# Two-layer conditioned trunk: gated FFNs, gated delta-rule heads and ALiBi attention

A Trainium2 kernel in Tile, and a series of changes to it. Each change is traced through the code, then its result is given.

The kernel keeps the activations transposed in eight `h` tiles and runs, per layer, an FFN, a mixer and a second FFN, with norms modulated by vectors computed from `c`. The FFN and mixer weights are listed in `units`; `w_load` brings them in on the SP queue, `halves` splits them (all but the narrow `T_BA` units) into a rounded part and a remainder on ScalarE and VectorE, and TensorE multiplies them in three passes per product. Most FFN weights are taken as pairs: `w_sums` forms four combinations on GpSimd, and `dense_pair` obtains four block products from seven multiplications. Nearly all working tiles share the 84 slots of tag `big`; `raws`, `sums` and `splits` hold weights loaded, combined and split ahead of use. Dependences between tile accesses give the semaphore waits, and slots of one tag are taken in the order in which the code first writes the tiles.

## The inputs

The reference program's inputs, by name, type and shape:

~~~text
x: float32 [1, 512, 1024]
c: float32 [1, 1024]
ada_w: float32 [2, 1024, 9216]
ada_b: float32 [2, 9216]
ln_ffn1: float32 [2, 1024]
ln_mix: float32 [2, 1024]
ln_ffn2: float32 [2, 1024]
ffn1_wg: float32 [2, 1024, 2816]
ffn1_wu: float32 [2, 1024, 2816]
ffn1_wd: float32 [2, 2816, 1024]
w_in: float32 [2, 1024, 8464]
conv_w: float32 [2, 4, 3072]
a_log: float32 [2, 8]
dt_bias: float32 [2, 8]
dn_norm: float32 [2, 128]
w_a: float32 [2, 1024, 1024]
w_b: float32 [2, 768, 1024]
w_o: float32 [2, 1024, 1024]
ffn2_wg: float32 [2, 1024, 2816]
ffn2_wu: float32 [2, 1024, 2816]
ffn2_wd: float32 [2, 2816, 1024]
final_norm: float32 [1024]
~~~

## The kernel

This version passes the check below. Parts that the changes do not touch are left out, as marked.

~~~python
import math
from contextlib import ExitStack
import concourse.bass as bass
import concourse.tile as tile
from concourse import mybir
from concourse._compat import with_exitstack
F32 = mybir.dt.float32
F32R = mybir.dt.float32r
I32 = mybir.dt.int32
AF = mybir.ActivationFunctionType
OP = mybir.AluOpType
AX = mybir.AxisListType
PSUM = bass.MemoryType.PSUM
DRAM = bass.MemoryType.DRAM
L = 2
D = 1024
S = 512
NF = 8
FF = 22
NT = 4
DH = 8
EPS = 1e-6
JOIN = (2, 1, 1, 1, 1, 1, 1, 0)
TAIL = 4
LAT, MARGIN = 150, 200
SUMS, SPREAD = 24, 54
NBIG = 84
AHEAD = 1.75
CHUNKS = ((0, 6), (6, 12), (12, 16), (16, 22))
T_BA = -1
T_DA = 32
T_GA = 50
T_GB = 58
MIX = ([("head", i) for i in range(4)] + [("pair", 0), ("pair", 1), ("head", 4), ("pair", 2), ("head", 5),
                                          ("pair", 3), ("head", 6), ("pair", 4), ("head", 7), ("pair", 5)])
def ffn_order(first):
    seq = [("gu", i) for i in range(first)]
    nxt = first
    for ci, (lo, hi) in enumerate(CHUNKS):
        while nxt < min(hi + 1, FF):
            seq.append(("pair", nxt))
            nxt += 2
        seq.append(("down", ci))
    return seq
def first_gu(l, f):
    return 4 if (l, f) == (0, 0) else 2
@with_exitstack
def trunk(ctx: ExitStack, tc: tile.TileContext, x, c, ada_w, ada_b, ln, w_gu, w_dn, w_in, w_ba, conv_w,
# ... lines 49 to 51 left out
    const = ctx.enter_context(tc.tile_pool(name="const", bufs=1))
    wp = ctx.enter_context(tc.tile_pool(name="wp", bufs=1))
    bigp = ctx.enter_context(tc.tile_pool(name="bigp", bufs=NBIG))
    dnp = ctx.enter_context(tc.tile_pool(name="dnp", bufs=1))
    sp = ctx.enter_context(tc.tile_pool(name="sp", bufs=2))
    psp = ctx.enter_context(tc.tile_pool(name="psp", bufs=8, space=PSUM))
    drp = ctx.enter_context(tc.tile_pool(name="drp", bufs=2, space=DRAM))
    uid = [0]
    def nm(s):
        uid[0] += 1
        return f"{s}_{uid[0]}"
    def big(s, shape=(128, 512), dt=F32):
        return bigp.tile(list(shape), dt, name=nm(s), tag="big")
    def bank(s, shape=(128, 512)):
        return psp.tile(list(shape), F32, name=nm(s), tag="ps")
    def small(s, shape, dt=F32, bufs=2):
        return sp.tile(list(shape), dt, name=nm(s), tag=s, bufs=bufs)
    clock, ready = {"S": 0.0, "D": 0.0}, {}
    est = {"mark": 0.0}
    PRICE = {"V": (66, 1.042), "A": (93, 0.83), "P": (150, 2.1)}
    class Engine:
        def __init__(self, key, engine):
            self.key, self.engine = key, engine
            clock[key] = 0.0
        def __getattr__(self, op):
            fn = getattr(self.engine, op)
            if op == "dma_start":
                return fn
            def issue(*args, **kw):
                out = kw["out"] if "out" in kw else args[0]
                ins = [v for v in [*args[1:], *(v for n_, v in kw.items() if n_ not in ("out", "accum_out"))]
                       if hasattr(v, "tensor")]
                t = max([clock[self.key]] + [ready.get(v.tensor.name, 0.0) + LAT for v in ins])
                if self.key == "T":
                    rate = 1 if any(v.dtype == F32R for v in ins) else 2 if op == "transpose" else 4
                    t += rate * out.free_size() / 2.4
                else:
                    base, rate = PRICE[self.key]
                    if self.key == "A":
                        base += 93 * sum(hasattr(kw.get(n_), "tensor") for n_ in ("scale", "bias", "accum_out"))
                    t += base + rate * max([v.free_size() for v in ins] + [out.free_size()])
                clock[self.key] = t
                for o_ in (out, kw.get("accum_out")):
                    if o_ is not None:
                        ready[o_.tensor.name] = t
                est["mark"] = max(est["mark"], t)
                return fn(*args, **kw)
            return issue
    V, A, P, T = (Engine(k_, e_) for k_, e_ in zip("VAPT", (nc.vector, nc.scalar, nc.gpsimd, nc.tensor)))
    def load(out, in_):
        clock["S"] = max(clock["S"], clock["T"], ready.get(in_.tensor.name, 0.0) + LAT) + 475
        clock["D"] = max(clock["D"], clock["S"] + 650) + 4 * math.prod(out.shape) / 360
        ready[out.tensor.name] = clock["D"] + 500
        est["mark"] = max(est["mark"], clock["D"] + 500)
        nc.sync.dma_start(out=out, in_=in_)
    cm = const.tile([128, 4, 128], F32, name="cm")
    triu, after, ident, onesm = (cm[:, i, :] for i in range(4))
    caT = [None, None]
    h = [big("h") for k in range(NF)]
    sel = const.tile([128, 16], F32, name="sel")
    after_r = const.tile([128, 128], F32R, name="after_r")
    lnt = const.tile([128, 3 * L, NF], F32, name="lnt")
    fin = const.tile([128, NF], F32, name="fin")
    adab = const.tile([128, L, 72], F32, name="adab")
    mod = const.tile([128, L, 72], F32, name="mod")
    acc2 = const.tile([128, L, 72, 2], F32, name="acc2")
    cw = const.tile([128, L, 24, 4], F32, name="cw")
    dnn = const.tile([128, L], F32, name="dnn")
    alog = const.tile([128, L, DH], F32, name="alog")
    dtb = const.tile([128, L, DH], F32, name="dtb")
    for k in range(NF):
        nc.sync.dma_start(out=h[k], in_=x[k])
    nc.sync.dma_start(out=cm[:, 2:, :], in_=cmask[:, 2:, :])
    def c_load():
        for i in range(2):
            caT[i] = big("ca")
            nc.sync.dma_start(out=caT[i], in_=bass.AP(tensor=c.tensor, offset=c.offset + 512 * i,
                                                      ap=[[0, 128], [1, 512]]))
    def c_silu():
        for i in range(2):
            t = big("ct")
            A.activation(out=t, in_=caT[i], func=AF.Tanh, scale=0.5)
            V.scalar_tensor_tensor(out=caT[i], in0=t, scalar=1.0, in1=caT[i], op0=OP.add, op1=OP.mult)
    c_load()
    lanes = {"post": [], "dn0": [], "dn1": [], "at": []}
    def step(lane):
        q = lanes[lane]
        i = 0
        while i < len(q):
            if q[i][1] <= clock["T"]:
                est["mark"] = 0.0
                try:
                    y = next(q[i][0])
                    if type(y) is list:
                        q[i][1] = max([ready.get(v.tensor.name, 0.0) for v in y] + [0.0]) + MARGIN
                    elif y is False:
                        q[i][1] = 0.0
                    else:
                        q[i][1] = est["mark"] + MARGIN
                except StopIteration:
                    q.pop(i)
                    continue
            if lane != "post":
                return
            i += 1
    def run(lane, gen):
        lanes[lane].append([gen, 0.0])
    def tick():
        for n in lanes:
            step(n)
        ada_tick()
    def drain(*names):
        while any(lanes[n] for n in names):
            t = clock["T"]
            for n in lanes:
                step(n)
            if clock["T"] == t:
                clock["T"] += 100
    units = []
    for l in range(L):
        for f in range(2):
            if f == 1:
                units.append((("in", l, T_BA), w_ba[l], 8))
                for kind, i in MIX:
                    for j in ((8, 0, 16) if kind == "head" else (T_DA, T_DA + 6, T_DA + 12)):
                        units.append((("in", l, j + i), w_in[l, j + i], 8))
                for o in range(8):
                    units.append((("in", l, T_GB + o), w_in[l, T_GB + o], 8))
                for o in range(8):
                    units.append((("b", l, o), w_b[l, o], 6))
                for o in range(8):
                    units.append((("in", l, 24 + o), w_in[l, 24 + o], 8))
                for o in range(8):
                    units.append((("in", l, T_GA + o), w_in[l, T_GA + o], 8))
                for o in range(8):
                    units.append((("a", l, o), w_a[l, o], 8))
                for o in range(8):
                    units.append((("o", l, o), w_o[l, o], 8))
            for kind, i in ffn_order(first_gu(l, f)):
                if kind == "gu":
                    for gu in range(2):
                        units.append((("gu", l, f, i, gu), w_gu[l, f, i, gu], 8))
                elif kind == "pair":
                    for gu in range(2):
                        for j in (i, i + 1):
                            units.append((("pair", l, f, j, gu), w_gu[l, f, j, gu], 8))
                else:
                    lo, hi = CHUNKS[i]
                    for o in range(8):
                        units.append((("dn", l, f, i, o),
                                      w_dn[l, f, o][:, lo * 128:hi * 128], hi - lo))
    jobs = []
    for n, u in enumerate(units):
        if u[0][0] != "pair":
            jobs.append((n, None))
        elif u[0][3] % 2 == 0:
            jobs += [(n, j) for j in range(7)]
    st = {"load": 0, "split": 0, "use": 0, "ahead": 3, "lead": 0, "raw": 4}
    raws, splits, sums = {}, {}, {}
    def w_load():
        n = st["load"]
        if n >= len(units):
            return
        key, src, nk = units[n]
        narrow = key[0] == "in" and key[2] == T_BA
        src = src.rearrange("p (k c) -> p k c", k=nk)
        if narrow:
            raws[n] = wp.tile([128, nk, 32], F32, name=nm("wb"), tag="wb", bufs=1)
            load(out=raws[n], in_=src)
        else:
            raws[n] = []
            for k0 in range(0, nk, 4):
                m = min(4, nk - k0)
                raws[n].append(big("wr", (128, m, 128)))
                load(out=raws[n][-1], in_=src[:, k0:k0 + m])
        st["load"] += 1
    def weight(job):
        return 4 if job[1] is None else 1
    def halves(r):
        wh, wl = big("wh", (128, r.shape[1], 128), F32R), big("wl", (128, r.shape[1], 128), F32R)
        A.activation(out=wh, in_=r, func=AF.Copy)
        V.tensor_tensor(out=wl, in0=r, in1=wh.bitcast(F32), op=OP.subtract)
        return wh, wl
    def w_sums(n):
        while st["load"] <= n + 1:
            w_load()
        (a11, a12), (a21, a22) = (raws[i] for i in (n, n + 1))
        s1, s2, s3, s4 = (big(f"ws{i}", (128, 4, 128)) for i in range(4))
        P.tensor_tensor(out=s1, in0=a21, in1=a22, op=OP.add)
        P.tensor_tensor(out=s2, in0=s1, in1=a11, op=OP.subtract)
        P.tensor_tensor(out=s3, in0=a11, in1=a21, op=OP.subtract)
        P.tensor_tensor(out=s4, in0=a12, in1=s2, op=OP.subtract)
        sums[n] = [s1, s2, s3, s4]
    def w_split(load=True):
        n, j = jobs[st["split"]]
        st["split"] += 1
        st["lead"] += weight((n, j))
        while st["load"] <= n:
            w_load()
        for n_, j_ in jobs[st["split"]:st["split"] + 4]:
            if j_ == 0 and n_ not in sums:
                w_sums(n_)
        if j is not None:
            if n not in sums:
                w_sums(n)
            s = sums[n]
            src = (raws[n][0], s[0], s[1], raws[n][1], s[2], s[3], raws[n + 1][1])[j]
            wh, wl = halves(src)
            splits[n, j] = [(wh[:, k, :], wl[:, k, :]) for k in range(4)]
            if j == 6:
                raws.pop(n), raws.pop(n + 1), sums.pop(n)
                w_fill()
            return
        nk = units[n][2]
        r = raws.pop(n)
        if units[n][0][0] == "in" and units[n][0][2] == T_BA:
            splits[n, None] = r
            w_fill()
            return
        parts = [halves(x) for x in r]
        splits[n, None] = [(parts[k // 4][0][:, k % 4, :], parts[k // 4][1][:, k % 4, :]) for k in range(nk)]
        if load:
            w_fill()
    def w_fill():
        while len(raws) < st["raw"] and st["load"] < len(units):
            w_load()
    def w_ahead(lead):
        while st["split"] < len(jobs) and st["lead"] < lead:
            w_split()
    def w_get(key, ahead=None, part=None):
        job = jobs[st["use"]]
        ahead = st["ahead"] if ahead is None else ahead
        assert units[job[0]][0] == key and job[1] == part, (units[job[0]][0], key, job, part)
        while st["split"] <= st["use"]:
            if ahead < 0:
                break
            w_split()
        st["use"] += 1
        st["lead"] -= weight(job)
        w_ahead(4 * ahead)
        return splits.pop(job)
    Q = 3
    def mm_list(lst, q=Q):
        for i, (ps, lhsT, rhs, start, stop) in enumerate(lst):
            T.matmul(ps, lhsT=lhsT, rhs=rhs, start=start, stop=stop, skip_group_check=q != Q)
            if i % q == q - 1:
                tick()
    def passes(w, xs, ks, sl=slice(0, S)):
        return ([(w[k][0], xs[k][0][:, sl]) for k in ks] + [(w[k][1], xs[k][0][:, sl]) for k in ks]
                + [(w[k][0], xs[k][1][:, sl]) for k in ks])
    def dense(key, xs):
        w = w_get(key)
        ps = bank("mm")
        lst = passes(w, xs, range(len(xs)))
        mm_list([(ps, a, b, i == 0, i == len(lst) - 1) for i, (a, b) in enumerate(lst)])
        return ps
    def dense_pair(keys, us, ts):
        X, Y, Z = bank("mX"), bank("mY"), bank("mZ")
        c1, c2 = big("c1"), big("c2")
        lo, hi = HALF
        def b(k0, sl):
            return [(us[k][0][:, sl], us[k][1][:, sl]) for k in range(k0, k0 + 4)]
        def copy(out, ps):
            A.activation(out=out, in_=ps[:, lo], func=AF.Copy)
        def add(out, ps):
            V.tensor_tensor(out=out, in0=ps[:, lo], in1=out, op=OP.add)
        for j, (ps, x, first, fn, out) in enumerate((
                (X, b(0, lo), True, copy, c1[:, lo]), (Z, ts[0], True, copy, c2[:, hi]),
                (X, ts[1], False, copy, c1[:, hi]), (Y, b(4, lo), True, add, c1[:, lo]),
                (X, ts[2], False, add, c2[:, hi]), (Z, b(4, hi), False, add, c1[:, hi]),
                (X, ts[3], False, copy, c2[:, lo]))):
            w = w_get(keys[0], part=j)
            lst = passes(w, x, range(4), lo)
            mm_list([(ps[:, lo], a_, b_, first and i == 0, i == len(lst) - 1)
                     for i, (a_, b_) in enumerate(lst)], 2 * Q)
            fn(out, ps)
        return c1, c2
    def dense_late(keys, xs):
        ws = [w_get(k_) for k_ in keys]
        pss = [bank("mm") for _ in keys]
        n = len(xs) - 1
        for w, ps in zip(ws, pss):
            lst = passes(w, xs, range(n))
            mm_list([(ps, a, b, i == 0, False) for i, (a, b) in enumerate(lst)])
        for w, ps in zip(ws, pss):
            lst = passes(w, xs, [n])
            mm_list([(ps, a, b, False, i == 2) for i, (a, b) in enumerate(lst)])
        return pss
    ada_seq = []
    for l in range(L):
        cols = []
# ... lines 343 to 345 left out
        for g in (3, 6):
            for k in range(8):
                cols += [8 * (g + 1) + k, 8 * g + k]
            cols += list(range(8 * (g + 2), 8 * (g + 3)))
        ada_seq += [(l, c_, i) for c_ in cols for i in range(2)]
    ada = {"pos": 0, "load": 0, "cnt": 0, "rate": 0.0, "stop": len(ada_seq)}
    ada_raw = {}
    NADA = 4
    def ada_load():
        n = ada["load"]
        if n < len(ada_seq):
            l, col, i = ada_seq[n]
            r = big("ad")
            load(out=r, in_=ada_w[l, col][:, 512 * i:512 * i + 512])
            ada_raw[n] = r
            ada["load"] += 1
    def ada_step(split=False):
        n = ada["pos"]
        while ada["load"] < min(n + (NADA if ada["rate"] > 0 else 1), ada["stop"]):
# ... lines 365 to 375 left out
    def ada_tick():
        if ada["rate"] <= 0 or ada["pos"] >= ada["stop"]:
            return
        ada["cnt"] += ada["rate"]
        while ada["cnt"] >= 1 and ada["pos"] < ada["stop"]:
            ada["cnt"] -= 1
            ada_step()
# ... lines 383 to 415 left out
    def rsqrt_small(E, v, n, s):
        for y in rsqrt_ops(E, v, n, s):
            pass
        return y
    nacc = {}
    HALF = [slice(0, 256), slice(256, 512)]
# ... lines 422 to 426 left out
        def add():
            if k:
                V.tensor_tensor(out=nacc["t"][:, sl], in0=nacc["t"][:, sl], in1=sq[:, sl], op=OP.add)
        return add
    def norm_acc(k, adds):
        adds.append(norm_sq(k))
        if len(adds) > 1:
            adds.pop(0)()
    class Norm:
        def __init__(self, t0, n):
            self.t0, self.n, self.acc = t0, n, nacc["t"]
        def sums(self):
            self.ps = bank("ns")
            self.b = self.ps[:, :128 * self.n] if self.n < NT else bank("nb")
# ... lines 441 to 446 left out
        def newton(self):
            v = small("nv", [128, self.n])
            V.tensor_scalar(out=v, in0=self.src, scalar1=1.0 / D, scalar2=EPS, op0=OP.mult, op1=OP.add)
            yield
            it = rsqrt_ops(V, v, self.n, "nr")
            for y in it:
                self.r = y
                yield
        def spread(self):
            for i in range(self.n):
                T.matmul(self.b[:, 128 * i:128 * i + 128], lhsT=self.r[:, i:i + 1].to_broadcast([128, 128]),
                         rhs=ident, start=True, stop=True)
    def gains(l, i):
        sh, sc = ada_need(l, 3 * i), ada_need(l, 3 * i + 1)
        G = small("G", [128, NF], bufs=4)
        V.scalar_tensor_tensor(out=G, in0=sc, scalar=1.0, in1=lnt[:, 3 * l + i, :], op0=OP.add, op1=OP.mult)
        return G, sh
# ... lines 464 to 469 left out
        def low():
            V.tensor_tensor(out=u[1][:, sl], in0=y, in1=u[0][:, sl].bitcast(F32), op=OP.subtract)
        return y, low
    def halves_sums(ys):
        lo, hi = HALF
        h12 = dnp.tile([128, 4, 2, 256], F32R, name=nm("th"), tag="MT")
        l12 = dnp.tile([128, 4, 2, 256], F32R, name=nm("tl"), tag="W")
        h34 = [dnp.tile([128, 2, 2, 256], F32R, name=nm("th"), tag=t_) for t_ in ("bt", "R")]
        ts = [[None] * 4 for _ in range(4)]
        for k in range(4):
            E = (P, V)[k % 2]
            a, b = big("ta", (128, 2, 256)), big("tb", (128, 2, 256))
            y0, y1 = ys[k], ys[k + 4]
            E.tensor_tensor(out=a[:, 0, :], in0=y0[:, hi], in1=y0[:, lo], op=OP.subtract)
            E.tensor_tensor(out=a[:, 1, :], in0=y1[:, hi], in1=a[:, 0, :], op=OP.subtract)
            E.tensor_tensor(out=b[:, 0, :], in0=y1[:, hi], in1=y0[:, hi], op=OP.subtract)
            E.tensor_tensor(out=b[:, 1, :], in0=y1[:, lo], in1=a[:, 1, :], op=OP.subtract)
            l34 = big("tl", (128, 2, 256), F32R)
            for q, (t, th, tl) in enumerate(((a, h12[:, k], l12[:, k]), (b, h34[k // 2][:, k % 2], l34))):
                A.activation(out=th, in_=t, func=AF.Copy)
                V.tensor_tensor(out=tl, in0=t, in1=th.bitcast(F32), op=OP.subtract)
                for i in range(2):
                    ts[2 * q + i][k] = (th[:, i, :], tl[:, i, :])
        return ts
    def pull(gen, n=1):
        for _ in range(n):
            next(gen, None)
    def tail(keys, xs, gt, nxt, Gs, adds):
# ... lines 498 to 502 left out
        def mms(j, hf):
            lst = passes(ws[j], xs, range(nk), HALF[hf])
            return [(pss[j][:, HALF[hf]], a, b, i == 0, i == len(lst) - 1) for i, (a, b) in enumerate(lst)]
        def upd(j, hf):
            o, sl = o0 + j, HALF[hf]
            V.scalar_tensor_tensor(out=h[o][:, sl], in0=pss[j][:, sl], scalar=gt[:, o:o + 1], in1=h[o][:, sl],
                                   op0=OP.mult, op1=OP.add)
            return norm_sq(o, sl)
# ... lines 511 to 520 left out
        def to(pos):
            nonlocal at
            mm_list(rest[at:pos])
            at = pos
# ... lines 525 to 535 left out
        def scaled(E, k, hf):
            z = zs[4 * hf + k // 2][:, k % 2, :]
            if E is A:
                A.activation(out=z, in_=h[k][:, HALF[hf]], func=AF.Copy, scale=fin[:, k:k + 1])
            else:
                E.tensor_scalar(out=z, in0=h[k][:, HALF[hf]], scalar1=fin[:, k:k + 1], scalar2=None, op0=OP.mult)
        def result(k, b, hf):
            z = zs[4 * hf + k // 2]
            V.tensor_tensor(out=z, in0=z, in1=b[:, None, :].to_broadcast([128, 2, 256]), op=OP.mult)
            nc.sync.dma_start(out=out[k:k + 2, :, HALF[hf]].rearrange("k p s -> p k s"), in_=z)
# ... lines 546 to 577 left out
        def first(k, hf):
            for w, p, thin in zip(nws, pn, narrow):
                if thin:
                    for j in range(k - 3, k + 1) if k % 4 == 3 else ():
                        c = slice(32 * (j % 4), 32 * (j % 4) + 32)
                        T.matmul(p[c, HALF[hf]], lhsT=w[:, j, :], rhs=ys.pop(j),
                                 start=j < 4, stop=j >= 4)
                else:
                    for part in range(2):
                        T.matmul(p[:, HALF[hf]], lhsT=w[k][part], rhs=us[k][0][:, HALF[hf]],
                                 start=k == 0 and part == 0, stop=False)
        def late(hf):
            return [(p[:, HALF[hf]], w[k][0], us[k][1][:, HALF[hf]], False, k == NF - 1)
                    for w, p, thin in zip(nws, pn, narrow) if not thin for k in range(NF)]
        def uo(k, hf):
            ys[k], low = u_ops(k, us[k], HALF[hf], (n0, n1)[hf].b, G[:, k:k + 1], sh[:, k:k + 1], yt[k])
            return low
        g1 = n1.newton()
        low = None
        for k in range(NF):
            nlow = uo(k, 0)
            if k == 1:
                adds.append(upd(TAIL - 1, 1))
                adds.pop(0)()
            if k == 2:
                adds.pop(0)()
            if k >= 4:
                pull(g1)
# ... lines 606 to 609 left out
            if k == 2:
                n1.sums()
            if k >= 4:
                pull(g1)
        low()
        pull(g1, 20)
        lt = late(0)
        mm_list(lt[:8])
        n1.spread()
        low = None
        for k in range(NF):
            nlow = uo(k, 1)
            if low:
                low()
            low = nlow
            mm_list(lt[8 + 3 * k:11 + 3 * k])
        low()
        w_ahead(12 if any(narrow) else 4)
        ts = None if any(narrow) else halves_sums(yt)
        for k in range(NF):
            first(k, 1)
        mm_list(late(1))
        return us, pn, ts
    def start(l, keys):
        n = len(keys)
        for t_, s_ in ((adab, ada_b), (lnt, ln)):
            nc.sync.dma_start(out=t_, in_=s_)
        def loads(k):
            if k < NF:
                ada_load()
                ada_load()
                for _ in range(JOIN[k]):
                    w_load()
                ada_load()
                ada_load()
# ... lines 645 to 652 left out
        for k in (2, 4, 1, 5, 6, 7):
            V.tensor_tensor(out=sqs[0], in0=sqs[0], in1=sqs[k], op=OP.add)
        c_silu()
        nm_ = Norm(0, NT)
        nm_.sums()
        pull(nm_.newton(), 20)
        nm_.spread()
        one = small("one", [128, NF], bufs=1)
        V.tensor_scalar(out=one, in0=adab[:, l, 8:16], scalar1=1.0, scalar2=None, op0=OP.add)
        y1s, us, ws, pss, ys = [], [], [], [], []
        def y1():
            if len(y1s) < NF:
                t = big("y1")
                V.tensor_tensor(out=t, in0=h[len(y1s)], in1=nm_.b, op=OP.mult)
                y1s.append(t)
        def mm(j, q, part, x):
            T.matmul(pss[j], lhsT=ws[j][q][part], rhs=us[q][x], start=q == part == x == 0,
                     stop=q == NF - 1 and x == 1)
        def joining(k):
            for _ in range(JOIN[k]):
                w_split(load=False)
                ws.append(w_get(keys[len(ws)], ahead=-1))
        def scales(k):
            for _ in range(2):
                ada_step(split=True)
        scales(0)
        for k in range(NF):
# ... lines 680 to 696 left out
            y1()
            V.tensor_tensor(out=u[1], in0=y, in1=u[0].bitcast(F32), op=OP.subtract)
            loads(k + 2)
            if k == 5:
# ... lines 701 to 713 left out
                pss.append(bank("mm"))
                for q in range(k + 1):
                    for part in range(2):
                        mm(j, q, part, 0)
                for q in range(k):
                    mm(j, q, 0, 1)
            for j in range(now):
                mm(j, k, 0, 1)
        A.activation(out=after_r, in_=after, func=AF.Copy)
        V.tensor_tensor(out=sel, in0=ident[:, 0:16], in1=ident[:, 32:48], op=OP.add)
        for g in (64, 96):
            V.tensor_tensor(out=sel, in0=sel, in1=ident[:, g:g + 16], op=OP.add)
        w_fill()
        w_ahead(4)
        return us, pss, halves_sums(ys)
    def split(y, s):
        hi, lo = big(s + "h", dt=F32R), big(s + "l", dt=F32R)
        A.activation(out=hi, in_=y, func=AF.Copy)
        V.tensor_tensor(out=lo, in0=y, in1=hi.bitcast(F32), op=OP.subtract)
        return hi, lo
    def ffn(l, f, us, pss, ts, nxt):
        act = {}
        st.update(ahead=AHEAD, raw=4)
        ada.update(rate=0.13, stop=min(len(ada_seq), 144 * l + 96 * f + 80))
        if (l, f) != (0, 0):
            c_load()
            c_silu()
        seq = ffn_order(first_gu(l, f))
        gt = None
        for kind, i in seq:
            if kind == "gu":
                pg, pu = pss.pop(0), pss.pop(0)
                t = big("t")
                A.activation(out=t, in_=pg, func=AF.Tanh, scale=0.5)
                g2 = big("g2")
                V.scalar_tensor_tensor(out=g2, in0=t, scalar=1.0, in1=pg, op0=OP.add, op1=OP.mult)
                y = big("ay")
                V.tensor_tensor(out=y, in0=g2, in1=pu, op=OP.mult)
                act[i] = split(y, "a")
            elif kind == "pair":
                g2s = dense_pair([("pair", l, f, j, 0) for j in (i, i + 1)], us, ts)
                for c_ in g2s:
                    t = big("t")
                    A.activation(out=t, in_=c_, func=AF.Tanh, scale=0.5)
                    V.scalar_tensor_tensor(out=c_, in0=t, scalar=1.0, in1=c_, op0=OP.add, op1=OP.mult)
                ups = dense_pair([("pair", l, f, j, 1) for j in (i, i + 1)], us, ts)
                for j, (c_, y) in enumerate(zip(g2s, ups)):
                    V.tensor_tensor(out=y, in0=c_, in1=y, op=OP.mult)
                    act[i + j] = split(y, "a")
            else:
                if gt is None:
                    g_ = ada_need(l, 6 * f + 2)
                    gt = small("gt", [128, NF])
                    V.tensor_scalar(out=gt, in0=g_, scalar1=0.25, scalar2=None, op0=OP.mult)
                lo, hi = CHUNKS[i]
                xs = [act.pop(j) for j in range(lo, hi)]
                last = i == len(CHUNKS) - 1
                st["ahead"] = 4 if last else AHEAD
                if last:
                    ada["rate"] = 0.0
                    Gs = gains(*nxt[:2]) if nxt else (None, None)
                    adds = []
                o = 0
                while o < (NF - TAIL if last else NF):
                    if last and o:
                        st["ahead"] = 3 + o
                    if last and o == 0:
                        pd = dense_late([("dn", l, f, i, q) for q in range(3)], xs)
                    else:
                        pd = [dense(("dn", l, f, i, o), xs)]
                    for p in pd:
                        V.scalar_tensor_tensor(out=h[o], in0=p, scalar=gt[:, o:o + 1], in1=h[o],
                                               op0=OP.mult, op1=OP.add)
                        if last:
                            norm_acc(o, adds)
                        o += 1
        return tail([("dn", l, f, i, q) for q in range(NF - TAIL, NF)], xs, gt, nxt, Gs, adds)
    def mixer(l, us, pss, _, nxt):
        hd = {}
        sc = {}
        def g_chain(pba):
            ba = big("ba")
            A.activation(out=ba, in_=pba, func=AF.Copy)
            yield
            pt = bank("bat", [128, NT, 16])
            for t in range(NT):
                T.matmul(pt[:, t, :], lhsT=ba[:, 128 * t:128 * t + 128], rhs=sel, start=True, stop=True)
            yield
            eb = small("eb", [128, NT, DH])
            A.activation(out=eb, in_=pt[:, :, :DH], func=AF.Exp, scale=-1.0)
            xa = small("xa", [128, NT, DH])
            V.tensor_tensor(out=xa, in0=pt[:, :, DH:], in1=dtb[:, l:l + 1, :].to_broadcast([128, NT, DH]),
                            op=OP.add)
            na = small("na", [128, NT, DH])
            V.scalar_tensor_tensor(out=na, in0=xa, scalar=-1.0, in1=xa, op0=OP.mult, op1=OP.min)
            V.tensor_scalar(out=xa, in0=xa, scalar1=0.0, scalar2=None, op0=OP.max)
            ea = small("ea", [128, DH])
            A.activation(out=ea, in_=alog[:, l, :], func=AF.Exp)
            en = small("en", [128, NT, DH])
            A.activation(out=en, in_=na, func=AF.Exp)
            P.tensor_scalar(out=eb, in0=eb, scalar1=1.0, scalar2=None, op0=OP.add)
            P.tensor_scalar(out=ea, in0=ea, scalar1=-1.0, scalar2=None, op0=OP.mult)
            yield
            beta = small("beta", [128, NT, DH])
            V.reciprocal(out=beta, in_=eb)
            dn_ = small("dn_", [128, NT, DH])
            P.tensor_scalar(out=dn_, in0=en, scalar1=2.0, scalar2=None, op0=OP.add)
            yield
            V.reciprocal(out=dn_, in_=dn_)
            P.tensor_tensor(out=en, in0=en, in1=dn_, op=OP.mult)
            P.tensor_tensor(out=dn_, in0=en, in1=en, op=OP.mult)
            p = small("pl", [128, NT, DH])
            P.tensor_scalar(out=p, in0=dn_, scalar1=2.0 / 15, scalar2=2.0 / 13, op0=OP.mult, op1=OP.add)
            for n in (11, 9, 7, 5, 3, 1):
                P.tensor_tensor(out=p, in0=p, in1=dn_, op=OP.mult)
                P.tensor_scalar(out=p, in0=p, scalar1=2.0 / n, scalar2=None, op0=OP.add)
            P.tensor_tensor(out=p, in0=p, in1=en, op=OP.mult)
            P.tensor_tensor(out=p, in0=p, in1=xa, op=OP.add)
            g = small("g", [128, NT, DH])
            P.tensor_tensor(out=g, in0=p, in1=ea[:, None, :].to_broadcast([128, NT, DH]), op=OP.mult)
            yield
            pg = bank("gs", [128, 3, NT, DH])
            for i, m in enumerate((triu, after, onesm)):
                T.matmul(pg[:, i], lhsT=m, rhs=g, start=True, stop=True)
            yield
            ex = small("ex", [128, 3, NT, DH])
            A.activation(out=ex, in_=pg, func=AF.Exp)
            neg = small("neg", [128, NT, DH])
            V.tensor_scalar(out=neg, in0=ex[:, 0], scalar1=-1.0, scalar2=None, op0=OP.mult)
            gh, gl = small("gh", [128, NT, DH], F32R), small("gl", [128, NT, DH], F32R)
            A.activation(out=gh, in_=g, func=AF.Copy)
            P.tensor_tensor(out=gl, in0=g, in1=gh.bitcast(F32), op=OP.subtract)
            sc.update(beta=beta, g=(gh, gl), eg=ex[:, 0], ed=ex[:, 1], el=ex[:, 2], neg=neg)
# ... lines 847 to 867 left out
        def head_prep(hh, MT, i, ds_m):
# ... lines 869 to 908 left out
            E = big("E", (128, NT, 128))
# ... lines 910 to 940 left out
        def inverse(MT, W, ds_m, second):
            while second and "scan" not in hd:
                yield False
            bt = dnp.tile([64, 32, 32], F32, name=nm("bt"), tag="bt")
            R = dnp.tile([64, 32, 32], F32, name=nm("R"), tag="R")
# ... lines 946 to 951 left out
            for j in range(31):
                n, m = 31 - j, j + 1
                tmp = dnp.tile([64, 256], F32, name=nm("tmp"), tag="tmp")
# ... lines 955 to 959 left out
            RT = dnp.tile([64, 32, 32], F32, name=nm("RT"), tag="bt")
# ... lines 961 to 963 left out
            for src in (R, RT):
                ds_ = drp.tile([4, 16, 32, 32], F32, name=nm("ds"), tag="ds2")
# ... lines 966 to 968 left out
            X = dnp.tile([128, 16, 64], F32, name=nm("X"), tag="R")
# ... lines 970 to 983 left out
            Y = big("Y", (128, 16, 32))
# ... lines 985 to 1004 left out
            for q in range(2):
# ... lines 1006 to 1012 left out
                Y = big("Y2", (128, 8, 64))
# ... lines 1014 to 1028 left out
        def scan(heads, W):
            st_ = None
            n = len(heads)
            for t in range(NT):
                tt = slice(128 * t, 128 * t + 128)
                if t:
# ... lines 1035 to 1038 left out
                    R = big("R", (128, 4, 128))
# ... lines 1040 to 1104 left out
            for t in range(NT):
                o = hd["o", h0, t]
                V.tensor_tensor(out=o, in0=o, in1=ro[:, :, t:t + 1].to_broadcast([128, 4, 128]), op=OP.mult)
                if h0 == 0:
                    yield
                    od = drp.tile([128, 4, 128], F32, name=nm("od"), tag="od", bufs=4)
# ... lines 1111 to 1151 left out
        def attn():
            def bias(p):
                if "al" not in pr.setdefault(p, {}):
                    pr[p]["al"] = [big("al") for a in range(2)]
                    for a in range(2):
                        load(out=pr[p]["al"][a], in_=alibi[2 * p + a])
            items = [(p, qt, a) for p in range(6) for qt in range(NT) for a in range(2)]
            N = len(items)
            pr, it = {}, {}
            for i in range(N + 5):
# ... lines 1162 to 1178 left out
                if 3 <= i < N + 3:
# ... lines 1180 to 1182 left out
                    for kt in range(qt + 1):
                        T.transpose(x["pT"][:, kt, :], x["sn"][:, kt * 128:kt * 128 + 128], ident)
                both = 5 <= i < N + 5 and items[i - 5][2] == 1
                yield [it[i - 5]["PT"]] if both else False
                if both:
                    p, qt, _ = items[i - 5]
                    xs, r = (it.pop(i - 6), it.pop(i - 5)), pr[p]
                    if qt == 0:
                        r["ob"] = bank("ob")
# ... lines 1192 to 1196 left out
                    if qt == NT - 1:
# ... lines 1198 to 1200 left out
                        else:
                            o_ = split(r["ob"], "ob")
                        hd["ob", p] = o_
                if i < N:
                    p, qt, a = items[i]
                    if (qt, a) == (NT - 1, 0) and p < 5:
                        bias(p + 1)
                    if (qt, a) == (0, 0):
                        while ("av", p) not in hd:
                            yield False
                        yield [hd["av", p], *hd["aq", p][0], *hd["ak", p][0], *hd["ak", p][1]]
# ... lines 1212 to 1214 left out
                        for t in range(NT):
                            T.transpose(pv[:, t, :], hd["av", p][:, 128 * t:128 * t + 128], ident)
                        r["v"] = big("avt", (128, NT, 128))
                        A.activation(out=r["v"], in_=pv, func=AF.Copy)
                    n = (qt + 1) * 128
                    ps = bank("as")
                    qs = slice(qt * 128, n)
                    for j in range(2):
                        T.matmul(ps[:, :n], lhsT=hd["aq", p][0][a][:, qs], rhs=hd["ak", p][j][a][:, :n],
                                 start=j == 0, stop=j == 1)
                    it[i] = {"s": ps}
                yield [it[j][n_] for j, n_ in ((i, "s"), (i - 3, "pT")) if 0 <= j < N]
        st.update(ahead=2, raw=3)
        dnh = small("dnh", [128, 1])
        V.tensor_scalar(out=dnh, in0=dnn[:, l:l + 1], scalar1=0.5, scalar2=None, op0=OP.mult)
        run("dn0", g_chain(pss.pop(0)))
        hs = drp.tile([NF, 128, S], F32, name=nm("hs"), tag="hs")
        for k in range(NF):
            nc.gpsimd.dma_start(out=hs[k], in_=h[k])
        grp = {}
        for kind, i in MIX:
            if kind == "head":
                if i % 4 == 0:
                    grp = dict(MT=dnp.tile([128, 16, 128], F32, name=nm("MT"), tag="MT"),
                               W=dnp.tile([128, 16, 128], F32, name=nm("W"), tag="W"),
                               ds=drp.tile([4, 16, 32, 32], F32, name=nm("dsm"), tag="dsm"))
                for kd, base in (("k", 8), ("q", 0), ("v", 16)):
                    ps = pss.pop(0) if pss else dense(("in", l, base + i), us)
                    run("post", qkv(kd, i, ps))
                lane = f"dn{i // 4}"
# ... lines 1245 to 1256 left out
                if i == 0:
                    run("at", attn())
        sg = []
        for o in range(8):
            if o == 7:
                obs = [split(hd["ob", p], "ob") for p in range(4)]
            ps = dense(("in", l, T_GB + o), us)
            t = big("sg")
            A.activation(out=t, in_=ps, func=AF.Tanh, scale=0.5)
            sg.append(t)
        drain("at")
        obs += [split(hd["ob", 4], "ob"), hd["ob", 5]]
        c_load()
        c_silu()
        ada.update(rate=0.18, stop=144 * l + 128)
        for o in range(8):
            ps = dense(("b", l, o), obs)
            V.scalar_tensor_tensor(out=sg[o], in0=sg[o], scalar=1.0, in1=ps, op0=OP.add, op1=OP.mult)
        for o in range(8):
            ps = dense(("in", l, 24 + o), us)
            t = big("zt")
            A.activation(out=t, in_=ps, func=AF.Tanh, scale=0.5)
            V.scalar_tensor_tensor(out=t, in0=t, scalar=1.0, in1=ps, op0=OP.add, op1=OP.mult)
            hd["z", o] = t
            if o % 4 == 3:
                run("dn1", post(list(range(o - 3, o + 1))))
        ga = []
# ... lines 1284 to 1291 left out
        for o in range(8):
            ps = dense(("a", l, o), oas)
            V.scalar_tensor_tensor(out=ga[o], in0=ga[o], scalar=1.0, in1=ps, op0=OP.add, op1=OP.mult)
            V.tensor_tensor(out=ga[o], in0=ga[o], in1=sg[o], op=OP.add)
            ms.append(split(ga[o], "m"))
        ada["rate"] = 0.0
        g_ = ada_need(l, 5)
        gt = small("gt", [128, NF])
        V.tensor_scalar(out=gt, in0=g_, scalar1=0.5, scalar2=None, op0=OP.mult)
        Gs, adds = gains(*nxt[:2]), []
        for k in range(NF):
            h[k] = big("h")
            nc.gpsimd.dma_start(out=h[k], in_=hs[k])
        o = 0
        st["ahead"] = 4
        while o < NF - TAIL:
            if o:
                st["ahead"] = 3 + o
            pd = (dense_late([("o", l, q) for q in range(3)], ms) if o == 0 else [dense(("o", l, o), ms)])
            for p in pd:
# ... lines 1312 to 1322 left out
def kernel(x, c, ada_w, ada_b, ln_ffn1, ln_mix, ln_ffn2, ffn1_wg, ffn1_wu, ffn1_wd, w_in, conv_w,
# ... lines 1324 to 1331 left out
    def cols(w):
        l_, k_, m_ = w.shape
        return np.ascontiguousarray(
            w.reshape(l_, k_ // 128, 128, m_ // 128, 128).transpose(0, 3, 2, 1, 4)).reshape(
                l_, m_ // 128, 128, k_)
    def per_part(v):
        v = np.asarray(v)
        v = v.reshape(v.shape[:-1] + (v.shape[-1] // 128, 128))
        return np.ascontiguousarray(np.moveaxis(v, -1, 0))
# ... lines 1341 to 1378 left out
    for name, a in arrays.items():
        a = np.ascontiguousarray(a)
        feed[f"in_{name}_dram"] = a
        args.append(nc.dram_tensor(f"in_{name}_dram", a.shape, mybir.dt.from_np(a.dtype), kind="ExternalInput").ap())
    args.append(nc.dram_tensor("out_0_dram", (NF, 128, S), F32, kind="ExternalOutput").ap())
# ... lines 1384 to 1392 left out
~~~

## The check

Each version is built for the chip and then run in the instruction-level simulator with its race detector on. The run must end, and the outputs must be finite and agree with the reference within bounds. A version can fail by a data race (a PSUM bank conflict among them), a semaphore race, a deadlock, NaN or inf, wrong values, a read of memory that it has not written, or a refusal by the build. The simulator fills memory that was never written with NaN and refuses most reads of bytes that still belong to an earlier tile. Tile gives a tile its slot at its first write; tiles of one tag take their slots in the order in which the code first writes them, while other ready work may be reordered; a deadlock over slots is found when the kernel is built.

## Change 1, to the kernel above

This one passes the check and is taken as given; a later change starts from it.

~~~diff
--- before.py
+++ after.py
@@ -260,7 +260,8 @@
             splits[n, j] = [(wh[:, k, :], wl[:, k, :]) for k in range(4)]
             if j == 6:
                 raws.pop(n), raws.pop(n + 1), sums.pop(n)
-                w_fill()
+                w_load()
+                w_load()
             return
         nk = units[n][2]
         r = raws.pop(n)
~~~

## Change 2, on top of change 1

~~~diff
--- before.py
+++ after.py
@@ -24,7 +24,7 @@
 TAIL = 4
 LAT, MARGIN = 150, 200
 SUMS, SPREAD = 24, 54
-NBIG = 84
+NBIG = 74
 AHEAD = 1.75
 CHUNKS = ((0, 6), (6, 12), (12, 16), (16, 22))
 T_BA = -1
@@ -106,7 +106,7 @@
         nc.sync.dma_start(out=out, in_=in_)
     cm = const.tile([128, 4, 128], F32, name="cm")
     triu, after, ident, onesm = (cm[:, i, :] for i in range(4))
-    caT = [None, None]
+    caT = [const.tile([128, 512], F32, name=f"ca{i}") for i in range(2)]
     h = [big("h") for k in range(NF)]
     sel = const.tile([128, 16], F32, name="sel")
     after_r = const.tile([128, 128], F32R, name="after_r")
@@ -124,7 +124,6 @@
     nc.sync.dma_start(out=cm[:, 2:, :], in_=cmask[:, 2:, :])
     def c_load():
         for i in range(2):
-            caT[i] = big("ca")
             nc.sync.dma_start(out=caT[i], in_=bass.AP(tensor=c.tensor, offset=c.offset + 512 * i,
                                                       ap=[[0, 128], [1, 512]]))
     def c_silu():
@@ -206,7 +205,8 @@
             jobs.append((n, None))
         elif u[0][3] % 2 == 0:
             jobs += [(n, j) for j in range(7)]
-    st = {"load": 0, "split": 0, "use": 0, "ahead": 3, "lead": 0, "raw": 4}
+    NRAW = 4
+    st = {"load": 0, "split": 0, "use": 0, "ahead": 3, "lead": 0}
     raws, splits, sums = {}, {}, {}
     def w_load():
         n = st["load"]
@@ -214,16 +214,10 @@
             return
         key, src, nk = units[n]
         narrow = key[0] == "in" and key[2] == T_BA
-        src = src.rearrange("p (k c) -> p k c", k=nk)
-        if narrow:
-            raws[n] = wp.tile([128, nk, 32], F32, name=nm("wb"), tag="wb", bufs=1)
-            load(out=raws[n], in_=src)
-        else:
-            raws[n] = []
-            for k0 in range(0, nk, 4):
-                m = min(4, nk - k0)
-                raws[n].append(big("wr", (128, m, 128)))
-                load(out=raws[n][-1], in_=src[:, k0:k0 + m])
+        r = (wp.tile([128, nk, 32], F32, name=nm("wb"), tag="wb", bufs=1) if narrow else
+             wp.tile([128, nk, 128], F32, name=nm("wr"), tag="wr", bufs=NRAW))
+        load(out=r, in_=src.rearrange("p (k c) -> p k c", k=nk))
+        raws[n] = r
         st["load"] += 1
     def weight(job):
         return 4 if job[1] is None else 1
@@ -235,7 +229,7 @@
     def w_sums(n):
         while st["load"] <= n + 1:
             w_load()
-        (a11, a12), (a21, a22) = (raws[i] for i in (n, n + 1))
+        (a11, a12), (a21, a22) = ((raws[i][:, 0:4], raws[i][:, 4:8]) for i in (n, n + 1))
         s1, s2, s3, s4 = (big(f"ws{i}", (128, 4, 128)) for i in range(4))
         P.tensor_tensor(out=s1, in0=a21, in1=a22, op=OP.add)
         P.tensor_tensor(out=s2, in0=s1, in1=a11, op=OP.subtract)
@@ -255,7 +249,7 @@
             if n not in sums:
                 w_sums(n)
             s = sums[n]
-            src = (raws[n][0], s[0], s[1], raws[n][1], s[2], s[3], raws[n + 1][1])[j]
+            src = (raws[n][:, 0:4], s[0], s[1], raws[n][:, 4:8], s[2], s[3], raws[n + 1][:, 4:8])[j]
             wh, wl = halves(src)
             splits[n, j] = [(wh[:, k, :], wl[:, k, :]) for k in range(4)]
             if j == 6:
@@ -267,14 +261,11 @@
         r = raws.pop(n)
         if units[n][0][0] == "in" and units[n][0][2] == T_BA:
             splits[n, None] = r
-            w_fill()
+            w_load()
             return
-        parts = [halves(x) for x in r]
+        parts = [halves(r[:, k0:min(k0 + 4, nk)]) for k0 in range(0, nk, 4)]
         splits[n, None] = [(parts[k // 4][0][:, k % 4, :], parts[k // 4][1][:, k % 4, :]) for k in range(nk)]
         if load:
-            w_fill()
-    def w_fill():
-        while len(raws) < st["raw"] and st["load"] < len(units):
             w_load()
     def w_ahead(lead):
         while st["split"] < len(jobs) and st["lead"] < lead:
@@ -724,7 +715,8 @@
         V.tensor_tensor(out=sel, in0=ident[:, 0:16], in1=ident[:, 32:48], op=OP.add)
         for g in (64, 96):
             V.tensor_tensor(out=sel, in0=sel, in1=ident[:, g:g + 16], op=OP.add)
-        w_fill()
+        for _ in range(2):
+            w_load()
         w_ahead(4)
         return us, pss, halves_sums(ys)
     def split(y, s):
@@ -734,11 +726,8 @@
         return hi, lo
     def ffn(l, f, us, pss, ts, nxt):
         act = {}
-        st.update(ahead=AHEAD, raw=4)
-        ada.update(rate=0.13, stop=min(len(ada_seq), 144 * l + 96 * f + 80))
-        if (l, f) != (0, 0):
-            c_load()
-            c_silu()
+        st["ahead"] = AHEAD
+        ada["rate"] = 0.13
         seq = ffn_order(first_gu(l, f))
         gt = None
         for kind, i in seq:
@@ -1225,7 +1214,8 @@
                                  start=j == 0, stop=j == 1)
                     it[i] = {"s": ps}
                 yield [it[j][n_] for j, n_ in ((i, "s"), (i - 3, "pT")) if 0 <= j < N]
-        st.update(ahead=2, raw=3)
+        st["ahead"] = 2
+        ada["rate"] = 0.06
         dnh = small("dnh", [128, 1])
         V.tensor_scalar(out=dnh, in0=dnn[:, l:l + 1], scalar1=0.5, scalar2=None, op0=OP.mult)
         run("dn0", g_chain(pss.pop(0)))
@@ -1267,9 +1257,6 @@
             sg.append(t)
         drain("at")
         obs += [split(hd["ob", 4], "ob"), hd["ob", 5]]
-        c_load()
-        c_silu()
-        ada.update(rate=0.18, stop=144 * l + 128)
         for o in range(8):
             ps = dense(("b", l, o), obs)
             V.scalar_tensor_tensor(out=sg[o], in0=sg[o], scalar=1.0, in1=ps, op0=OP.add, op1=OP.mult)
~~~

The change moves raw weights to tag `wr` with four slots and `caT` to `const`, lowers `NBIG`, drops `w_fill`, and loads `c` once. Two things are to be checked: whether `w_sums`, called ahead in `w_split`, can get its `wr` slots before `halves` reads the older raws, and whether `caT` holds the right values for every later reader.

`first_gu(0, 0)` is 4, so units 0 to 7 are single jobs and job 8 is `(8, 0)`, the first part of the pair of units 8 and 9. When `start` splits job 4, `w_split` scans jobs 5 to 8 and calls `w_sums(8)` before it reaches `r = raws.pop(n)` and `halves` for unit 4. `w_sums` loads through unit 9. Each of these units is now one `wr` tile, and the tag has four slots.

Units 4, 5, 6 and 7, none yet split, hold the four. Unit 8 needs a slot that the `halves` of one of them must release, and the `halves` of unit 4 comes first. That `halves` first-writes `wh` of tag `big`, and the code first-writes `ws0` of the same tag ahead of it. `ws0` is `a21` plus `a22`, both slices of unit 9, whose load follows that of unit 8.

`caT` is in order: one `c_load` fills it, `c_silu` in `start` rewrites it once in place, and the calls in `ffn` and `mixer` are removed. But unit 8 waits for `wh`, `wh` for `ws0`, `ws0` for unit 9, and unit 9 for unit 8.

Verdict: it deadlocks.

Result: the version deadlocked.

~~~text
DeadlockException: Deadlock detected!
Tile wr_90_335 (needed by I-336, InstDMACopy from kernel.py::106) is waiting for a slot of tag 'wr' of pool 'wp' (bufs=4); all of that tag's slots are held by wr_70_276, wr_85_325, wr_88_331, wr_89_333.
If the tiles on a line above must be live at the same time, raise bufs= for their tag or give some of them another tag.
  line 1375, in kernel: with tile.TileContext(nc) as tc:
~~~

## Change 3, to the kernel above

~~~diff
--- before.py
+++ after.py
@@ -723,7 +723,8 @@
         V.tensor_tensor(out=sel, in0=ident[:, 0:16], in1=ident[:, 32:48], op=OP.add)
         for g in (64, 96):
             V.tensor_tensor(out=sel, in0=sel, in1=ident[:, g:g + 16], op=OP.add)
-        w_fill()
+        for _ in range(2):
+            w_load()
         w_ahead(4)
         return us, pss, halves_sums(ys)
     def split(y, s):
~~~

In `start`, the change replaces `w_fill()` before `w_ahead(4)` with two calls of `w_load()`. Two things are to be checked: whether `w_split` and `w_sums` load every unit of `raws` they read when only two calls are made beforehand, and whether the resulting order of first writes among `wr`, `ws` and `wh`/`wl` tiles lets each obtain a `big` slot.

`JOIN` sums to 8, the single units split in the loop of `start`. Splitting unit 4 scans job 8, so `w_sums(8)` has loaded through unit 9; `loads(5)` and `loads(6)` can add one unit each later, so `raws` holds units 8 to 11 at most. The two calls add two. `w_ahead(4)` starts at lead 0 and splits parts 0 to 3 of unit 8 from unit 8 and `sums[8]`. Part 3 scans job 15, and `w_sums(10)` loads through unit 11 before reading. Every unit read is loaded.

First writes go `wr`, `wh`/`wl` of parts 0 to 2, `ws`, then part 3; `ws` reads only units 10 and 11, loaded in front of it. Still needed are `h` 8, `us` 16, `ys` 8, `raws` 12, `sums` 8, parts 8 and `caT` 2: 62. A turn of `halves_sums` adds three and frees two `ys`.

In the first pair, six parts take 12, `act` 8, `l34` 4 and `c1`, `c2` 2, with `ys` gone: 72, and four `ad` tiles make 76 of 84. Part 6 takes two more, 78, and then pops two units and `sums[8]`.

Verdict: it passes the check.

Result: the version passed the check.

## Change 4, to the kernel above

~~~diff
--- before.py
+++ after.py
@@ -207,7 +207,8 @@
         elif u[0][3] % 2 == 0:
             jobs += [(n, j) for j in range(7)]
     st = {"load": 0, "split": 0, "use": 0, "ahead": 3, "lead": 0, "raw": 4}
-    raws, splits, sums = {}, {}, {}
+    raws, splits, sums, pend = {}, {}, {}, []
+    ADD_AGE = 3
     def w_load():
         n = st["load"]
         if n >= len(units):
@@ -218,6 +219,17 @@
         if narrow:
             raws[n] = wp.tile([128, nk, 32], F32, name=nm("wb"), tag="wb", bufs=1)
             load(out=raws[n], in_=src)
+        elif key[0] == "pair":
+            second = key[3] % 2 == 1
+            raws[n] = [big("wr", (128, 4, 128)) for k0 in range(2)]
+            for i in range(2):
+                load(out=raws[n][i], in_=src[:, 4 * i:4 * i + 4])
+            if second:
+                pend.append([0, raws[n][0], src[:, 4:]])
+                pend.append([0, sums[n - 1][0], src[:, :4]])
+            else:
+                sums[n] = [big("ws3", (128, 4, 128))]
+                load(out=sums[n][0], in_=src[:, :4])
         else:
             raws[n] = []
             for k0 in range(0, nk, 4):
@@ -225,6 +237,12 @@
                 raws[n].append(big("wr", (128, m, 128)))
                 load(out=raws[n][-1], in_=src[:, k0:k0 + m])
         st["load"] += 1
+    def w_add(age=0):
+        while pend and pend[0][0] >= age:
+            _, out, src = pend.pop(0)
+            nc.gpsimd.dma_start(out=out, in_=src, accum_op=OP.add)
+        for p in pend:
+            p[0] += 1
     def weight(job):
         return 4 if job[1] is None else 1
     def halves(r):
@@ -235,24 +253,24 @@
     def w_sums(n):
         while st["load"] <= n + 1:
             w_load()
-        (a11, a12), (a21, a22) = (raws[i] for i in (n, n + 1))
-        s1, s2, s3, s4 = (big(f"ws{i}", (128, 4, 128)) for i in range(4))
-        P.tensor_tensor(out=s1, in0=a21, in1=a22, op=OP.add)
-        P.tensor_tensor(out=s2, in0=s1, in1=a11, op=OP.subtract)
-        P.tensor_tensor(out=s3, in0=a11, in1=a21, op=OP.subtract)
-        P.tensor_tensor(out=s4, in0=a12, in1=s2, op=OP.subtract)
-        sums[n] = [s1, s2, s3, s4]
+        w_add()
+        (a11, a12), (s1, a22) = (raws[i] for i in (n, n + 1))
+        s2, s4 = (big(f"ws{i}", (128, 4, 128)) for i in (2, 4))
+        P.tensor_tensor(out=s2, in0=s1, in1=a11, op=OP.add)
+        P.tensor_tensor(out=s4, in0=a12, in1=s2, op=OP.add)
+        sums[n] = [s1, s2, *sums[n], s4]
     def w_split(load=True):
         n, j = jobs[st["split"]]
         st["split"] += 1
         st["lead"] += weight((n, j))
         while st["load"] <= n:
             w_load()
+        w_add(ADD_AGE)
         for n_, j_ in jobs[st["split"]:st["split"] + 4]:
-            if j_ == 0 and n_ not in sums:
+            if j_ == 0 and len(sums.get(n_, ())) < 4:
                 w_sums(n_)
         if j is not None:
-            if n not in sums:
+            if len(sums[n]) < 4:
                 w_sums(n)
             s = sums[n]
             src = (raws[n][0], s[0], s[1], raws[n][1], s[2], s[3], raws[n + 1][1])[j]
@@ -308,6 +326,7 @@
     def dense_pair(keys, us, ts):
         X, Y, Z = bank("mX"), bank("mY"), bank("mZ")
         c1, c2 = big("c1"), big("c2")
+        c3 = big("c3")[:, :256]
         lo, hi = HALF
         def b(k0, sl):
             return [(us[k][0][:, sl], us[k][1][:, sl]) for k in range(k0, k0 + 4)]
@@ -315,6 +334,9 @@
             A.activation(out=out, in_=ps[:, lo], func=AF.Copy)
         def add(out, ps):
             V.tensor_tensor(out=out, in0=ps[:, lo], in1=out, op=OP.add)
+        def copy_add(out, ps):
+            copy(c3, ps)
+            V.tensor_tensor(out=out, in0=c3, in1=out, op=OP.add)
         for j, (ps, x, first, fn, out) in enumerate((
                 (X, b(0, lo), True, copy, c1[:, lo]), (Z, ts[0], True, copy, c2[:, hi]),
                 (X, ts[1], False, copy, c1[:, hi]), (Y, b(4, lo), True, add, c1[:, lo]),
~~~

The change forms two of the four pair-weight sums with accumulating DMAs queued in `pend`, and the other two with additions in `w_sums`. Two things are to be checked: whether each accumulating DMA of `w_add` follows its destination's load and precedes its readers, and whether the four entries of `sums[n]` equal the combinations, signs included, that `dense_pair` expects.

Both entries of `pend` are appended by `w_load` of a pair's second unit, after the plain `load` of each destination. `w_sums` loads that unit and then calls `w_add()`, whose age 0 empties `pend`. The accumulation is issued from GpSimd, the queue that the Trainium skill's page on DMA names for it, and writes the tile the load wrote, so the tracked dependence makes it wait. The readers, the addition for `s2` and the later `halves`, follow in the code. This order holds.

In the kernel, `s2` is s1 − a11, `s3` is a11 − a21 and `s4` is a12 − s2. Now `ws3` is loaded with a11 and a21 is accumulated onto it, giving a11 + a21; `s2` becomes s1 + a11, and `s4` becomes a12 + s2.

The seven rows of `dense_pair` are unchanged, and `copy_add` stands in none of them. Part 2 therefore puts 2·a11·`ts[1]` too much into `X`, and part 5 puts 2·s1·`b(4, hi)` too much into `Z`. Only `c1[:, lo]`, from parts 0 and 3, is right; `c1[:, hi]` and all of `c2` carry wrong products into `act` and `h`.

Verdict: it gives wrong values.

Result: the version gave wrong values.

~~~text
output 0 (1, 512, 1024): relative error 1.392e+00 (under 2e-2 is asked for); farthest at (0, 70, 126): 19.357179641723633 for -9.141660690307617
~~~

## Change 5, to the kernel above

~~~diff
--- before.py
+++ after.py
@@ -624,7 +624,7 @@
             low = nlow
             mm_list(lt[8 + 3 * k:11 + 3 * k])
         low()
-        w_ahead(12 if any(narrow) else 4)
+        w_ahead(12)
         ts = None if any(narrow) else halves_sums(yt)
         for k in range(NF):
             first(k, 1)
@@ -724,7 +724,7 @@
         for g in (64, 96):
             V.tensor_tensor(out=sel, in0=sel, in1=ident[:, g:g + 16], op=OP.add)
         w_fill()
-        w_ahead(4)
+        w_ahead(12)
         return us, pss, halves_sums(ys)
     def split(y, s):
         hi, lo = big(s + "h", dt=F32R), big(s + "l", dt=F32R)
~~~

The change raises the lead passed to `w_ahead` to 12 before `halves_sums`, both in `start` and in `tail`. Two things are to be checked: whether in `start` the added `wh`/`wl` tiles leave enough `big` slots for `halves_sums` to finish, and whether in `tail` they fit beside `us`, `yt`, `raws` and `sums` until `dense_pair` releases them.

In `start` the lead is 0, so `w_ahead(12)` splits seven parts of unit 8 and five of unit 10: 24 `wh`/`wl` tiles. Part 6 pops two units and `sums[8]`, `w_fill` restores four units (8 tiles), and part 3 of unit 10 adds `sums[12]` to `sums[10]` (8 tiles). With `h` 8, `us` 16, `ys` 8 and `caT` 2 this is 74. A turn of `halves_sums` writes `a`, `b` and `l34` and frees two `ys`, so the first turn peaks at 77. Afterwards 70 remain, and the four `gu` steps reach 79 of 84 and leave 78, which four `ad` tiles raise to 82.

In `tail` the same 40 stand beside `h` 8, `us` 16 and `yt` 8: 72, or 75 in a turn. `nws` holds 16 more, but its remaining readers, the matmuls of `first(k, 1)` and `late(1)`, write only PSUM and read `us` written earlier, so they run without a new `big` slot and release those.

The next `ffn` starts from 68 plus `caT` and two `gu` steps. In `dense_pair` each part releases two tiles, and nothing is split until the lead falls below 7.

Verdict: it passes the check.

Result: the version passed the check.
